# A change to a kernel

A Trainium2 kernel in raw Bass for eight cores. Each change is traced through the code before it is run; then its result is given, and at the end why.

## The inputs

From the reference program:

~~~python
D_MODEL = 1024
BATCH = 8
SEQ = 2048
DEPTH = 2
DEC_BATCH = 128
DEC_SEQ = 4
PAST_LEN = 16384
PAGE_SIZE = 128
N_MIXERS = 2
N_RET_LAYERS = (DEPTH + 1) // 2
N_SWA_LAYERS = DEPTH // 2
RET_HEADS = 4
RET_DK = 256
RET_DV = 512
RET_CHUNK = 128
SWA_Q_HEADS = 16
SWA_KV_HEADS = 4
SWA_GROUP = SWA_Q_HEADS // SWA_KV_HEADS
SWA_HEAD_DIM = 64
WINDOW = 128
SWA_BLOCK = 128
ROPE_THETA = 10000.0
D_FF = -(-8 * D_MODEL // (3 * 256)) * 256
EPS = 1e-6
kernel_name = "retnet_swa_sink_hybrid_step"
F32 = jnp.float32
def setup_inputs(seed: int = 0) -> dict:
    key = jax.random.key(seed)
    ks = jax.random.split(key, 16)
    nrm = lambda k, shape, scale: jax.random.normal(k, shape, F32) * scale
    ret_in_w = 2 * RET_HEADS * RET_DK + 2 * RET_HEADS * RET_DV
    swa_in_w = (SWA_Q_HEADS + 2 * SWA_KV_HEADS) * SWA_HEAD_DIM
    buf = min(WINDOW, PAST_LEN)
    return {
        "x_prompt": nrm(ks[0], (BATCH, SEQ, D_MODEL), 1.0),
        "x_sample": nrm(ks[1], (DEC_BATCH, DEC_SEQ, D_MODEL), 1.0),
        "state_ret": nrm(ks[2], (N_RET_LAYERS, DEC_BATCH, RET_HEADS, RET_DK, RET_DV), 0.3),
        "cache_swa_k": nrm(ks[3], (N_SWA_LAYERS, DEC_BATCH, buf, SWA_KV_HEADS, SWA_HEAD_DIM), 1.0),
        "cache_swa_v": nrm(ks[4], (N_SWA_LAYERS, DEC_BATCH, buf, SWA_KV_HEADS, SWA_HEAD_DIM), 1.0),
        "norm_mix": 1.0 + nrm(ks[5], (DEPTH, D_MODEL), 0.02),
        "norm_ffn": 1.0 + nrm(ks[6], (DEPTH, D_MODEL), 0.02),
        "w_ret_in": nrm(ks[7], (N_RET_LAYERS, D_MODEL, ret_in_w), D_MODEL ** -0.5),
        "w_ret_out": nrm(ks[8], (N_RET_LAYERS, RET_HEADS * RET_DV, D_MODEL), (RET_HEADS * RET_DV) ** -0.5),
        "w_swa_in": nrm(ks[9], (N_SWA_LAYERS, D_MODEL, swa_in_w), D_MODEL ** -0.5),
        "w_swa_out": nrm(ks[10], (N_SWA_LAYERS, SWA_Q_HEADS * SWA_HEAD_DIM, D_MODEL), (SWA_Q_HEADS * SWA_HEAD_DIM) ** -0.5),
        "swa_q_norm": 1.0 + nrm(ks[11], (N_SWA_LAYERS, SWA_HEAD_DIM), 0.02),
        "swa_k_norm": 1.0 + nrm(ks[12], (N_SWA_LAYERS, SWA_HEAD_DIM), 0.02),
        "swa_sinks": nrm(ks[13], (N_SWA_LAYERS, SWA_Q_HEADS), 1.0),
        "w_ffn_in": nrm(ks[14], (DEPTH, D_MODEL, 2 * D_FF), D_MODEL ** -0.5),
        "w_ffn_out": nrm(ks[15], (DEPTH, D_FF, D_MODEL), D_FF ** -0.5),
    }
~~~

## The kernel

This version passes the check below. Parts that the changes do not touch are left out, as marked.

~~~python
from contextlib import ExitStack
import itertools
import numpy as np
import concourse.bass as bass
import concourse.mybir as mybir
from concourse.bass_utils import run_bass_kernel_spmd
F32 = mybir.dt.float32
BF16 = mybir.dt.bfloat16
AF = mybir.ActivationFunctionType
ALU = mybir.AluOpType
AX = mybir.AxisListType
ENGS = ("pe", "act", "dve", "pool", "sp")
D = 1024
SEQ = 2048
NT = 16
NS = 64
NB = 16
TS = 4
PAST = 16384
RH, RDK, RDV = 4, 256, 512
QH, KVH, HD = 16, 4, 64
DFF = 2816
NU = DFF // 128
EPS = 1e-6
TOKS = SEQ + NS
LOOK = {"pe": 48, "act": 32, "dve": 32, "pool": 24, "sp": 24}
WINDOW = {"pe": 4000, "act": 4000, "dve": 4000, "pool": 4000, "sp": 1500}
LAT = {"pe": 0.28, "act": 0.12, "dve": 0.12, "pool": 0.15, "sp": 0.1}
SAME = {"pe": 0.0, "act": 0.06, "dve": 0.06, "pool": 0.1, "sp": 0.0}
TBL_PEN = 120
EPS_T = 0.05
RESERVE = 2
AHEAD = 12
DMA_RATE = 190e3
class Op:
    __slots__ = ("eng", "emit", "deps", "idx", "sig", "sigcnt", "slot", "cnt", "is_dma", "waits", "pre_slot_wait", "seq", "dur", "tbl", "reg", "vbs", "fin", "st",
                 "know", "prio", "nbytes")
    def __init__(self, eng, emit):
        self.eng = eng
        self.emit = emit
        self.deps = []
        self.idx = -1
        self.sig = False
        self.sigcnt = 0
        self.slot = None
# ... lines 46 to 70 left out
class PV:
# ... lines 72 to 79 left out
    def rearrange(self, pat, **kw):
        f = self.fn
        return PV(self.vb, lambda b: f(b).rearrange(pat, **kw))
    def unsqueeze(self, d):
        f = self.fn
        return PV(self.vb, lambda b: f(b).unsqueeze(d))
    def broadcast_to(self, shp):
        f = self.fn
        return PV(self.vb, lambda b: f(b).broadcast_to(shp))
# ... lines 89 to 92 left out
class Prog:
# ... lines 94 to 96 left out
        self.last_w = {}
        self.readers = {}
        self.slot_cnt = {}
        self.stack = ExitStack()
# ... lines 101 to 108 left out
    def sbuf(self, name, shape, dtype):
        return self.stack.enter_context(self.nc.sbuf_tensor(name, list(shape), dtype))
    def psum(self, name, shape, dtype):
        return self.stack.enter_context(self.nc.psum_tensor(name, list(shape), dtype))
# ... lines 113 to 115 left out
    def _first_touch(self, k, deps):
        n = self._name(k)
        ks = self.keys_of.setdefault(n, set())
# ... lines 119 to 132 left out
    def _track(self, op, reads, writes):
        deps = op.deps
# ... lines 135 to 153 left out
    def op(self, eng, emit, reads=(), writes=(), after=(), dur=0.3, tbl=None):
# ... lines 155 to 161 left out
        vs = {}
# ... lines 163 to 171 left out
    def dma(self, eng, out, in_, slot, reads=(), writes=(), new_gen=True, after=(), **kw):
        def emit(e, out=out, in_=in_, kw=kw):
            return e.dma_start(out=out, in_=in_, **kw)
        o = Op(eng, emit)
        o.is_dma = True
        self.nseq += 1
        o.seq = self.nseq
        o.prio = self.nseq + self.bias
        nb = 4
        for d_ in out.shape:
            nb *= d_
        o.nbytes = nb
        o.idx = len(self.ops[eng])
        self.ops[eng].append(o)
        o.deps.extend(after)
        c = self.slot_cnt.get(slot, 0)
        if new_gen:
            o.pre_slot_wait = c
        o.slot = slot
        o.cnt = c + 1
        self.slot_cnt[slot] = c + 1
        self._track(o, reads, writes)
        return o
# ... lines 195 to 221 left out
    def schedule(self):
# ... lines 223 to 228 left out
        for o in sorted(allops, key=lambda x: x.seq):
# ... lines 230 to 239 left out
            for d in ds.values():
                succ[id(d)].append((o, o.is_dma and d.is_dma and d in extra and d not in o.deps and o.pre_slot_wait == 0))
# ... lines 242 to 280 left out
        def decide(e):
# ... lines 282 to 294 left out
            for p, sq, i in few:
# ... lines 296 to 322 left out
                key = (q, k2, sq)
# ... lines 324 to 328 left out
        while done < total:
# ... lines 330 to 392 left out
            for s_, issue_only in succ[id(o)]:
                k = id(s_)
                tt = st + 0.1 if issue_only else (fin if s_.eng != e or o.is_dma else t_eng[e] + SAME[e])
# ... lines 396 to 407 left out
    def build(self, resched=True):
# ... lines 409 to 415 left out
        while moved:
            moved = False
            for e in ENGS:
                ops = self.ops[e]
                kn = known[e]
                while ptr[e] < len(ops):
# ... lines 422 to 445 left out
                    for k, v in sorted(need.items(), key=lambda kv: -(via[kv[0]].seq if kv[0] in via else 0)):
# ... lines 447 to 449 left out
                        o.waits.append((k, v))
                        if k[0] == "eng":
                            self.ops[k[1]][v].sig = True
                            src = self.ops[k[1]][v].know
                        else:
                            src = via[k].know if k in via else None
# ... lines 456 to 475 left out
        for e in ENGS:
            self.sems[e] = self.stack.enter_context(nc.semaphore("s_" + e))
        for s in self.slot_cnt:
            self.slot_sems[s] = self.stack.enter_context(nc.semaphore("d_" + str(s)))
# ... lines 480 to 516 left out
def build_consts():
# ... lines 518 to 531 left out
    qrow = np.zeros((RH, 128 + NS), np.float32)
    tt = np.tile(np.arange(TS, dtype=np.float32), NB)
# ... lines 534 to 537 left out
    kcol = np.zeros((128, 2 * RH), np.float32)
# ... lines 539 to 546 left out
    sdec = np.zeros((NS, RH, NS), np.float32)
# ... lines 548 to 571 left out
class Builder:
# ... lines 573 to 579 left out
        self.P = Prog(nc)
        self.din = {}
        self.dout = {}
        self.uid = 0
    def inp(self, name, shape):
        self.din[name] = self.nc.dram_tensor(name, list(shape), F32, kind="ExternalInput").ap()
        return self.din[name]
    def outp(self, name, shape):
        self.dout[name] = self.nc.dram_tensor(name, list(shape), F32, kind="ExternalOutput").ap()
        return self.dout[name]
    def init_mem(self, total_f32):
        self.R = self.P.sbuf("R", [128, total_f32], F32)
        self.R_total = total_f32 * 4
        self.live = {}
# ... lines 594 to 606 left out
        self.live[name] = (off, size)
# ... lines 608 to 641 left out
        for d_ in ap.shape[1:]:
            n *= d_
        return n
    def mm(self, out, lhsT, rhs, start, stop, reads, writes):
        return self.P.op("pe", lambda e: e.matmul(real(out), lhsT=lhsT, rhs=rhs, start=start, stop=stop), reads, writes,
                         dur=max(0.029, self._fsz(out) * 0.000422))
    def tr(self, out, in_, ident, reads, writes):
        return self.P.op("pe", lambda e: e.transpose(out=real(out), in_=in_, identity=ident), reads, writes, dur=0.06)
    _TBL = {"Silu": "silu", "Sqrt": "sqrt", "Exp": "exp", "Ln": "exp"}
    def act(self, out, in_, func, reads, writes, **kw):
        tbl = self._TBL.get(getattr(func, "name", str(func)).split(".")[-1])
        return self.P.op("act", lambda e: e.activation(out=real(out), in_=real(in_), func=func, **kw), reads, writes,
                         dur=(0.38 if "accum_out" in kw else 0.19) + self._fsz(out) * 0.000833, tbl=tbl)
    def _vd(self, out, eng):
        return 0.25 + self._fsz(out) * 0.0022 if eng == "pool" else 0.15 + self._fsz(out) * 0.00104
    def tt(self, out, in0, in1, op, reads, writes, eng="dve"):
        return self.P.op(eng, lambda e: e.tensor_tensor(out=out, in0=real(in0), in1=real(in1), op=op), reads, writes, dur=self._vd(out, eng))
    def ts(self, out, in0, s1, s2, op0, op1, reads, writes, eng="dve"):
# ... lines 660 to 664 left out
    def stt(self, out, in0, scalar, in1, op0, op1, reads, writes, eng="dve"):
        return self.P.op(eng, lambda e: e.scalar_tensor_tensor(out=out, in0=real(in0), scalar=scalar, in1=real(in1), op0=op0, op1=op1), reads, writes,
                         dur=self._vd(out, eng))
    def cp(self, out, in_, reads, writes, eng="dve"):
# ... lines 669 to 671 left out
    def memset(self, ap, val, writes, eng="dve"):
# ... lines 673 to 678 left out
    def bank(self, n=1, pin=False):
        vid = len(self.P.vb_of)
        vb = VBank(vid, n, pin)
        self.P.vb_of[vid] = vb
        return (vb, 0), [("ps", vid, j) for j in range(n)]
    def psf(self, i, n=1):
        vb, j = i
        PS = self.PS
        return PV(vb, lambda b: PS[:, b + j:b + j + n, :].rearrange("p a b -> p (a b)"))
    def psb(self, i):
        vb, j = i
        PS = self.PS
        return PV(vb, lambda b: PS[:, b + j, :].bitcast(BF16))
# ... lines 692 to 695 left out
class Mega(Builder):
    def plan_weights(self):
# ... lines 698 to 701 left out
        def rowpiece(name, w, r0, nchunk):
            pieces.append((name, [nchunk, D], w[r0:r0 + nchunk * 128, :].rearrange("(c p) n -> p c n", p=128)))
        wri, wro = d["w_ret_in"], d["w_ret_out"]
        only = self.only
        for h in range(RH if "ret" in only else 0):
            colpiece(f"rq{h}", wri, h * RDK, RDK)
            colpiece(f"rk{h}", wri, RH * RDK + h * RDK, RDK)
            colpiece(f"rv{h}", wri, 2 * RH * RDK + h * RDV, RDV)
            colpiece(f"rg{h}", wri, 2 * RH * RDK + RH * RDV + h * RDV, RDV)
            rowpiece(f"ro{h}", wro, h * RDV, RDV // 128)
        def ffn(l):
            wi, wo = d[f"w_ffn_in{l}"], d[f"w_ffn_out{l}"]
            u0 = 0
            for gi, G in enumerate(FFN_GROUPS):
                colpiece(f"fg{l}_{gi}", wi, u0 * 128, G * 128)
                colpiece(f"fu{l}_{gi}", wi, DFF + u0 * 128, G * 128)
                rowpiece(f"fo{l}_{gi}", wo, u0 * 128, G)
# ... lines 719 to 721 left out
        if "swa" in only:
            for j in range(3):
                colpiece(f"si{j}", d["w_swa_in"], j * 512, 512)
            rowpiece("so", d["w_swa_out"], 0, 8)
        if "ffn1" in only:
            ffn(1)
        self.W = {}
        self.wkey = {}
# ... lines 730 to 736 stand in the diff
                ptr = 0
            ev = [x for x in live if not (ptr + n <= x[0] or x[0] + x[1] <= ptr)]
            live = [x for x in live if x not in ev]
            live.append((ptr, n, name))
            v = self.WA[:, ptr:ptr + n].rearrange("p (a b) -> p a b", a=shp[0])
# ... lines 742 to 752 stand in the diff
            w = self.P.last_w.get(key)
            rs = self.P.readers.get(key, [])
            assert op.deps is not None
            op.deps.extend(rs)
            if w is not None:
                op.deps.append(w)
# ... lines 759 to 768 stand in the diff
        self.norm_ctx = {}
    def rsq(self, out, in_, n, keys):
        self.ts(in_, in_, EPS, None, ALU.add, None, keys, keys, eng="pool")
        self.tt(out, in_, self.mhalf[0:n, :].broadcast_to(list(in_.shape)), ALU.pow, keys + ["mhalf"], keys, eng="pool")
    def norm_tile(self, gi, t, part="ab"):
        n = 128 if t < NT else NS
        if "a" in part:
            i = self.norm_cnt % 2
            self.norm_cnt += 1
            self.norm_ctx[t] = i
            hb, hk = self.hbs[i], f"hb{i}"
            st = self.nst[:, i, :]
            sk = ("nst", i)
            xk = ("X", t)
            x = self.X[0:n, t, :]
            self.act(hb[0:n, :], x, AF.Square, [xk], [hk, sk], scale=D ** -0.5, accum_out=st[0:n, 0:1])
            self.rsq(st[0:n, 1:2], st[0:n, 0:1], n, [sk])
            self.act(hb[0:n, :], x, AF.Copy, [xk, sk], [hk], scale=st[0:n, 1:2])
        if "b" in part:
            i = self.norm_ctx.pop(t)
            hb, hk = self.hbs[i], f"hb{i}"
            bi, bk = self.bank()
            pb = self.psb(bi).rearrange("p (a b) -> p a b", a=8)
            for c in range(8):
                self.tr(pb[:, c, 0:n], hb[0:n, c * 128:(c + 1) * 128], self.ident[0:n, 0:n], [hk, "ident"], bk)
            self.tt(self.HT[:, :, t * 128:t * 128 + n], pb[:, :, 0:n], self.gainT[:, gi, :].unsqueeze(2).broadcast_to([128, 8, n]), ALU.mult,
                    bk + ["gainT"], [("HT", t)])
    def retention(self, next_norm):
        P = self.P
        lg = _ret_lg()
        g128 = [float(np.exp(np.float32(128.0) * lg[h])) for h in range(RH)]
        g4 = [float(np.exp(np.float32(4.0) * lg[h])) for h in range(RH)]
        A = self.alloc
        rcos, rsin = self.rcos, self.rsin
# ... lines 803 to 810 stand in the diff
        ta = A("ta", [512], F32); tb = A("tb", [512], F32)
        vc = [A(f"vc{i}", [512], BF16) for i in range(2)]; sg4 = A("sg4", [4, 512], BF16)
        sTm = [A(f"sTm{i}", [128], BF16) for i in range(2)]
        ktok = [A(f"ktok{i}", [256], BF16) for i in range(2)]
        gated = A("gated", [512], BF16); oTg = A("oTg", [4, 128], BF16)
        Sf = A("Sf", [2, 512], F32); Sb = A("Sb", [2, 512], BF16)
        rst = A("rst", [2, 4], F32)
        qr_s = A("qr_s", [2, NS], BF16); kr_s = A("kr_s", [2, NS], BF16); qd_s = A("qd_s", [2, NS], BF16)
        v_s = A("v_s", [512], BF16); sg_s = A("sg_s", [512], BF16); ktok_s = A("ktok_s", [256], BF16)
        sTm_s = A("sTm_s", [NS], BF16)
        qpad = [A(f"qpad{i}", [2, NS], BF16) for i in range(2)]
        kpad = [A(f"kpad{i}", [256], BF16) for i in range(2)]
        S0 = [A(f"S0_{i}", [2, 512], F32) for i in range(2)]
        S0b = A("S0b", [2, 512], BF16)
        for i in range(2):
            self.memset(qpad[i], 0.0, [f"qpad{i}"])
        HT, X, ident = self.HT, self.X, self.ident
        state, ss_out, sp_out = self.din["state"], self.dout["ss_out"], self.dout["sp_out"]
        gcnt = [0]
        pend_nb = []
        def rope(ps_i, keys, n, tok0, out, outkey, scale):
# ... lines 832 to 842 stand in the diff
            w = self.W[wname]
            for oc in range(2):
                for dc in range(8):
                    self.mm(self.psf((bi[0], bi[1] + oc))[:, 0:n], w[:, dc, oc * 128:(oc + 1) * 128], HT[:, dc, tok0:tok0 + n],
                            dc == 0, dc == 7, [self.wkey[wname]] + htkeys, [bk[oc]])
            return bi, bk
        def proj_tm(wname, n, tok0, htkeys):
            bi, bk = self.bank(1)
            w = self.W[wname]
            for dc in range(8):
                self.mm(self.psf(bi)[0:n, :], HT[:, dc, tok0:tok0 + n], w[:, dc, :], dc == 0, dc == 7,
                        [self.wkey[wname]] + htkeys, bk)
            return bi, bk
        def gn_elem(n, o_bank, o_keys, sgbuf, sgkey):
            i = gcnt[0] % 2
            gcnt[0] += 1
            r_ = rst[:, i, :]; rk = ("rst", i)
            self.act(gated[0:n, :], self.psf(o_bank)[0:n, :], AF.Square, o_keys, ["gated", rk], scale=RDV ** -0.5, accum_out=r_[0:n, 0:1])
            self.rsq(r_[0:n, 2:3], r_[0:n, 0:1], n, [rk])
            self.stt(gated[0:n, :], self.psf(o_bank)[0:n, :], r_[0:n, 2:3], sgbuf[0:n, :], ALU.mult, ALU.mult,
                     o_keys + [rk, sgkey], ["gated"])
        def gn_tr(n):
            ti, tk = self.bank()
            pb = self.psb(ti).rearrange("p (a b) -> p a b", a=8)
            for ec in range(4):
                self.tr(pb[:, ec, 0:n], gated[0:n, ec * 128:(ec + 1) * 128], ident[0:n, 0:n], ["gated", "ident"], tk)
            self.act(oTg[:, :, 0:n], pb[:, 0:4, 0:n], AF.Copy, tk, ["oTg"])
        def gn_out(h, n, xt):
            yi, yk = self.bank(2)
            wo = self.W[f"ro{h}"]
            for hf in range(2):
                for ec in range(4):
                    self.mm(self.psf((yi[0], yi[1] + hf))[0:n, :], oTg[:, ec, 0:n], wo[:, ec, hf * 512:(hf + 1) * 512], ec == 0, ec == 3,
                            ["oTg", self.wkey[f"ro{h}"]], [yk[hf]])
            xv = X[0:n, xt, :]
            self.tt(xv, xv, self.psf(yi, 2)[0:n, :], ALU.add, [("X", xt)] + yk, [("X", xt)])
            if h == RH - 1 and "nonext" not in self.dbg:
                if n == 128:
                    next_norm(xt, "a")
                    pend_nb.append(xt)
                else:
                    next_norm(xt)
        for h in range(RH):
            P.dma("sp", decT, c["c_decT"][:, h, :], slot="c2", writes=["decT"])
# ... lines 887 to 920 stand in the diff
            for s in range(4):
                tok0 = s * 512
                htk = [("HT", 4 * s + i) for i in range(4)]
                qb = qr[s % 2]; kb = kr[s % 2]; qbk = f"qr{s % 2}"; kbk = f"kr{s % 2}"
                bi, bk = proj_fm(f"rq{h}", 512, tok0, htk)
                rope(bi, bk, 512, tok0, qb, qbk, 1.0)
                bi, bk = proj_fm(f"rk{h}", 512, tok0, htk)
                rope(bi, bk, 512, tok0, kb, kbk, 1.0 / 16.0)
# ... lines 929 to 934 stand in the diff
                    t0 = cidx * 128
                    hk1 = [("HT", cidx)]
                    i2 = cidx % 2
                    qdb = qd[i2]; qdk = f"qd{i2}"
                    stb = sTm[i2]; stk = f"sTm{i2}"
                    ktb = ktok[i2]; ktk = f"ktok{i2}"
                    vcb = vc[i2]; vck = f"vc{i2}"
# ... lines 942 to 944 left out
                    s0k = f"S0_{r}"; qpk = f"qpad{r}"; kpk = f"kpad{r}"
                    ti, tk = self.bank()
                    pb = self.psb(ti).rearrange("p (a b) -> p a b", a=8)
                    for hf in range(2):
                        self.tr(pb[:, hf, :], kb[:, hf, c0:c0 + 128], ident, [kbk, "ident"], tk)
                    self.act(ktb, pb[:, 0:2, :].rearrange("p a b -> p (a b)"), AF.Copy, tk + ["kcol"], [ktk], scale=kcol[:, h:h + 1])
                    self.act(S0b.rearrange("p a b -> p (a b)"), S0[r].rearrange("p a b -> p (a b)"), AF.Copy, [s0k], ["S0b"])
                    self.cp(qpad[r][:, :, 4 * b:4 * b + 4], qd_s[:, :, 4 * b:4 * b + 4], ["qd_s"], [qpk])
                    self.ts(kpad[r][0:NS, :], ktok_s[0:NS, :], rowmask[0:NS, b:b + 1], None, ALU.mult, None, ["ktok_s", "rowmask"], [kpk])
                    bi, bk = proj_tm(f"rv{h}", 128, t0, hk1)
                    self.act(vcb, self.psf(bi), AF.Copy, bk, [vck])
                    ui, uk = self.bank(2)
                    for hf in range(2):
                        self.mm(self.psf((ui[0], ui[1] + hf)), ktb[:, hf * 128:(hf + 1) * 128], vcb, True, True, [ktk, vck], [uk[hf]])
                    Sfv = Sf.rearrange("p a b -> p (a b)")
                    self.stt(Sfv, Sfv, g128[h], self.psf(ui, 2), ALU.mult, ALU.add, ["Sf"] + uk, ["Sf"])
# ... lines 961 to 974 left out
                    si, sk_ = self.bank()
# ... lines 976 to 1010 left out
    def ffn(self, l, last, next_norm=None):
        P = self.P
        A = self.alloc
# ... lines 1014 to 1018 left out
        HT, X = self.HT, self.X
        tiles = [(s * 512, 512, [("HT", 4 * s + i) for i in range(4)]) for s in range(4)] + [(SEQ, NS, [("HT", NT)])]
        ng = len(FFN_GROUPS)
        uidx = 0
        for gi, G in enumerate(FFN_GROUPS):
            wg, wu, wo = self.W[f"fg{l}_{gi}"], self.W[f"fu{l}_{gi}"], self.W[f"fo{l}_{gi}"]
            kg, ku, ko = self.wkey[f"fg{l}_{gi}"], self.wkey[f"fu{l}_{gi}"], self.wkey[f"fo{l}_{gi}"]
            for si, (tok0, n, htk) in enumerate(tiles):
                ab = aT[si % 2]; abk = f"aT{t}{si % 2}"
                for u in range(G):
                    sb = sgl[uidx % 2]; sbk = f"sgl{t}{uidx % 2}"
                    uidx += 1
                    g2_, gk2 = self.bank(2)
                    gi_, gk = g2_, gk2[0:1]
                    ui_, uk = (g2_[0], 1), gk2[1:2]
                    for dc in range(8):
                        self.mm(self.psf(gi_)[:, 0:n], wg[:, dc, u * 128:(u + 1) * 128], HT[:, dc, tok0:tok0 + n], dc == 0, dc == 7,
                                [kg] + htk, gk)
                    for dc in range(8):
                        self.mm(self.psf(ui_)[:, 0:n], wu[:, dc, u * 128:(u + 1) * 128], HT[:, dc, tok0:tok0 + n], dc == 0, dc == 7,
                                [ku] + htk, uk)
                    self.act(sb[:, 0:n], self.psf(gi_)[:, 0:n], AF.Silu, gk, [sbk])
                    self.tt(ab[:, u, 0:n], sb[:, 0:n], self.psf(ui_)[:, 0:n], ALU.mult, [sbk] + uk, [(abk, u)])
                pend_norm = []
                for tt_ in range((n + 127) // 128):
                    m = min(128, n - tt_ * 128)
                    xt = (tok0 // 128 + tt_) if tok0 < SEQ else NT
                    yi, yk = self.bank(2)
                    for hf in range(2):
                        for u in range(G):
# ... lines 1049 to 1055 stand in the diff
                        if xt < NT:
                            P.dma("sp", self.dout["yp"][xt * 128:(xt + 1) * 128, :], xv, slot="yo", reads=[("X", xt)], new_gen=False)
                        else:
# ... lines 1059 to 1064 stand in the diff
        c = self.din
        scos = A("scos", [NT + 1, 32], F32); ssin = A("ssin", [NT + 1, 32], F32)
        gq = A("gq", [2, 64], F32)
        esink = A("esink", [16], F32); esinkp = A("esinkp", [16], F32)
        ones = A("ones", [128], BF16)
        P.dma("sp", scos, c["c_scos"][:, :, :], slot="c0", writes=["scos"])
        P.dma("sp", ssin, c["c_ssin"][:, :, :], slot="c1", writes=["ssin"])
        P.dma("sp", gq[:, 0, :], c["swa_q_norm"][0:1, :].partition_broadcast(128), slot="c5", writes=[("gq", 0)])
        P.dma("sp", gq[:, 1, :], c["swa_k_norm"][0:1, :].partition_broadcast(128), slot="c8", writes=[("gq", 1)])
        P.dma("sp", esink, c["swa_sinks"][0:1, :].partition_broadcast(128), slot="c6", writes=["esink"])
        for hk_ in range(4):
            for hf in range(2):
                for g_ in range(2):
                    hd = 4 * hk_ + 2 * g_ + hf
                    col = hk_ * 4 + hf * 2 + g_
                    P.dma("sp", esinkp[:, col:col + 1], c["swa_sinks"][0:1, hd:hd + 1].partition_broadcast(128), slot="c7",
                          writes=[("esinkp", col)], new_gen=False)
        self.memset(ones, 1.0, ["ones"])
        self.swa_c = (scos, ssin, gq, esink, esinkp, ones)
    def swa(self, next_norm):
        P = self.P
        A = self.alloc
        c = self.din
        HT, X, ident = self.HT, self.X, self.ident
        scos, ssin, gq, esink, esinkp, ones = self.swa_c
        band, cmask, nmask = self.band, self.cmask, self.nmask
# ... lines 1091 to 1109 left out
        wso, kso = self.W["so"], self.wkey["so"]
# ... lines 1111 to 1160 left out
        def front_tr(n_, fr):
# ... lines 1162 to 1166 left out
            ti, tk = self.bank()
            pb = self.psb(ti).rearrange("p (a b) -> p a b", a=8)
# ... lines 1169 to 1171 left out
            ti, tk = self.bank()
            pb = self.psb(ti).rearrange("p (a b) -> p a b", a=8)
# ... lines 1174 to 1176 left out
        def scores(n_, hk_):
# ... lines 1178 to 1182 left out
            si, sk_ = self.bank(2)
# ... lines 1184 to 1189 left out
            src = self.psf(si, 2).rearrange("p (h x) -> p h x", h=2)[:, :, 0:w_].rearrange("p h (k x) -> p h k x", k=nkb)
# ... lines 1191 to 1221 left out
        def o_tr(n_):
            ti, tk = self.bank()
            pb = self.psb(ti).rearrange("p (a b) -> p a b", a=8)
            for cc in range(8):
                self.tr(pb[:, cc, :], o_n[:, 2 * cc:2 * cc + 2, :].rearrange("p a b -> p (a b)"), ident, [("o_n", cc // 4), "ident"], tk)
            self.act(oT, pb, AF.Copy, tk, ["oT"])
        def o_mm(n_):
            yi, yk = self.bank(2)
            for hf in range(2):
                for cc in range(8):
                    self.mm(self.psf((yi[0], hf)), oT[:, cc, :], wso[:, cc, hf * 512:(hf + 1) * 512], cc == 0, cc == 7, ["oT", kso], [yk[hf]])
            xv = X[:, n_, :]
            self.tt(xv, xv, self.psf(yi, 2), ALU.add, [("X", n_)] + yk, [("X", n_)])
            next_norm(n_, "a")
        for n_ in range(nblk):
            if n_ == 0:
                front_tr(0, front(128, 0, [("HT", 0)], 0, mk_vdst(0), False))
            fr = None
            for pr in range(2):
                scores(n_, 2 * pr)
                scores(n_, 2 * pr + 1)
                if pr == 0 and n_ + 1 < nblk:
                    fr = front(128, (n_ + 1) * 128, [("HT", n_ + 1)], n_ + 1, mk_vdst(n_ + 1), n_ + 1 == NT - 1)
                pvmm(n_, 2 * pr)
                pvmm(n_, 2 * pr + 1)
            if fr is not None:
                front_tr(n_ + 1, fr)
            o_tr(n_)
            o_mm(n_)
# ... lines 1251 to 1258 stand in the diff
        pn = A("pn", [16, NS], BF16)
        kc = [A(f"kc{i}", [256], F32) for i in range(2)]; vcc = [A(f"vcc{i}", [256], F32) for i in range(2)]
        kcd = A("kcd", [4, 2, 64], BF16); vcd = [A(f"vcd{i}", [4, 2, 64], BF16) for i in range(2)]
        kTc = A("kTc", [4, 128], BF16); pc = [A(f"pc{i}", [16, TS], BF16) for i in range(2)]
        def vdst_s(ps, bk):
            self.act(vfs[0:NS, :], ps[0:NS, 256:512], AF.Copy, bk, ["vfs"])
            self.act(vdn[0:NS], ps[0:NS, 256:512].rearrange("p (a b) -> p a b", a=4).unsqueeze(2).broadcast_to([NS, 4, 2, 64]), AF.Copy,
                     bk, ["vdn"])
        q_r, qrk, kdup, kdk = front(NS, SEQ, [("HT", NT)], NT, vdst_s, True)
        self.free("qa", "qb_", "sq", "tabs0", "tabs1", "sst")
        dsb = A("dsb", [16, NS], F32); o_sn = A("o_sn", [16, NS], BF16)
        for b in range(NB):
            P.dma("sp", ks_out[b, 124:128, :], kf[4 * b:4 * b + 4, :], slot="kso2", reads=["kf"], new_gen=False)
            P.dma("sp", vs_out[b, 124:128, :], vfs[4 * b:4 * b + 4, :], slot="vso2", reads=["vfs"], new_gen=False)
        ti, tk = self.bank()
        pb = self.psb(ti).rearrange("p (a b) -> p a b", a=8)
        for cc in range(8):
            self.tr(pb[:, cc, 0:NS], q_r[0:NS, 2 * cc:2 * cc + 2, :].rearrange("p a b -> p (a b)"), ident[0:NS, 0:NS], [qrk, "ident"], tk)
        self.act(qT_s, pb[:, :, 0:NS], AF.Copy, tk, ["qT_s"])
        ti, tk = self.bank()
        pb = self.psb(ti).rearrange("p (a b) -> p a b", a=8)
        for hk_ in range(4):
            self.tr(pb[:, hk_, 0:NS], kdup[0:NS, hk_, :, :].rearrange("p a b -> p (a b)"), ident[0:NS, 0:NS], [kdk, "ident"], tk)
        self.act(kTd_s, pb[:, 0:4, 0:NS], AF.Copy, tk, ["kTd_s"])
        si, sk_ = self.bank(2)
        for hf in range(2):
# ... lines 1285 to 1308 left out
        for b in range(NB):
# ... lines 1310 to 1317 left out
            ti, tk = self.bank()
            pb = self.psb(ti).rearrange("p (a b) -> p a b", a=8)
# ... lines 1320 to 1322 left out
            si, sk_ = self.bank(2)
# ... lines 1324 to 1328 left out
            pc4 = pcb.rearrange("p (k h g) t -> p k h (g t)", k=4, h=2)
            for hf in range(2):
                self.act(pc4[:, :, hf, :], self.psf((si[0], si[1] + hf))[:, 0:32].rearrange("p (k x) -> p k x", k=4), AF.Exp, [sk_[hf]], [pck],
                         scale=HD ** -0.5)
# ... lines 1333 to 1346 left out
        for hk_ in range(4):
            sl = slice(hk_ * 256, (hk_ + 1) * 256)
            self.tt(o_sn[:, 4 * hk_:4 * hk_ + 4, :].rearrange("p x (b t) -> p b x t", t=TS),
                    oacc[:, sl].rearrange("p (b x t) -> p b x t", x=4, t=TS), dsf[:, sl].rearrange("p (b x t) -> p b x t", x=4, t=TS),
                    ALU.mult, [ok_[hk_ // 2], "dsb"], ["o_sn"])
        xv = X[0:NS, NT, :]
        for hf2 in range(2):
            yi, yk = self.bank(2)
            for hf in range(2):
                idx = 0
                for hk_ in range(4):
                    for g_ in range(2):
                        cch = 2 * hk_ + g_
                        lh = o_sn[hf * 64:(hf + 1) * 64, hk_ * 4 + hf * 2 + g_, :]
                        self.mm(self.psf((yi[0], yi[1] + hf))[0:NS, :], lh, wso[hf * 64:(hf + 1) * 64, cch, hf2 * 512:(hf2 + 1) * 512],
                                idx == 0, idx == 7, ["o_sn", kso], [yk[hf]])
                        idx += 1
            xh = xv[:, hf2 * 512:(hf2 + 1) * 512]
            for hf in range(2):
                self.tt(xh, xh, self.psf((yi[0], yi[1] + hf))[0:NS, :], ALU.add, [("X", NT), yk[hf]], [("X", NT)])
        next_norm(NT)
        self.free("scos", "ssin", "gq", "esink", "esinkp", "ones",
                  "q_r0", "kdup0", "kdup1", "kf",
                  "vfs", "vdn", "qT_s", "kTd_s", "pn", "kc0", "kc1", "vcc0", "vcc1", "kcd", "vcd0", "vcd1", "kTc", "pc0", "pc1",
                  "dsb", "o_sn")
    def build(self, consts):
# ... lines 1373 to 1379 stand in the diff
        for k, v in consts.items():
            inp(k, v.shape)
        outp("yp", [SEQ, D]); outp("ys", [NS, D]); outp("sp_out", [RH, RDK, RDV]); outp("ss_out", [NB, RH, RDK, RDV])
        outp("kp", [128, 256]); outp("vp", [128, 256]); outp("ks", [NB, 128, 256]); outp("vs", [NB, 128, 256])
        st = self.stage
        if isinstance(st, (set, frozenset, tuple, list)):
            self.only = set(st)
# ... lines 1387 to 1390 left out
        self.X = self.alloc("Xbuf", [NT + 1, D], F32)
        self.HT = self.alloc("HTbuf", [8, TOKS], BF16)
        self.WA = self.alloc("WAbuf", [W_ELEMS], BF16)
        self.ident = self.alloc("ident", [128], BF16)
        self.mhalf = self.alloc("mhalf", [1], F32)
        self.memset(self.mhalf, -0.5, ["mhalf"])
        P.dma("pool", self.ident, self.din["c_ident"][:, :], slot="cid", writes=["ident"])
        self.band = self.alloc("band", [2, 128], BF16)
        self.cmask = self.alloc("cmask", [TS], BF16)
# ... lines 1400 to 1419 stand in the diff
            self.retention(nn(1))
        else:
            self.free("rcos", "rsin")
            for t in allt:
                self.norm_tile(1, t)
        if "dumpx" in self.dbg:
            for t in range(NT):
                P.dma("sp", self.dout["yp"][t * 128:(t + 1) * 128, :], self.X[:, t, :], slot="yo", reads=[("X", t)], new_gen=False)
# ... lines 1428 to 1431 left out
        else:
            for t in allt:
                self.norm_tile(2, t)
        if "swa" in only:
            self.swa(nn(3))
        else:
            for t in allt:
                self.norm_tile(3, t)
# ... lines 1440 to 1449 left out
        m = Mega(stage=stage)
        nc = m.build(consts)
        _CACHE[stage] = (nc, consts)
    return _CACHE[stage]
def kernel(x_prompt, x_sample, state_ret, cache_swa_k, cache_swa_v, norm_mix, norm_ffn,
           w_ret_in, w_ret_out, w_swa_in, w_swa_out, swa_q_norm, swa_k_norm, swa_sinks,
           w_ffn_in, w_ffn_out, _stage=99):
# ... lines 1457 to 1463 stand in the diff
    }
    shared.update(consts)
    in_maps = []
    for c in range(8):
        m = dict(shared)
        m["xp"] = f(x_prompt[c])
        m["xs"] = f(x_sample[NB * c:NB * (c + 1)]).reshape(NS, D)
        m["state"] = f(state_ret[0, NB * c:NB * (c + 1)])
        m["ck"] = f(cache_swa_k[0, NB * c:NB * (c + 1)]).reshape(NB, 128, 256)
        m["cv"] = f(cache_swa_v[0, NB * c:NB * (c + 1)]).reshape(NB, 128, 256)
        in_maps.append(m)
    res = run_bass_kernel_spmd(nc, in_maps, core_ids=list(range(8)))
    rs = res.results
    y_p = np.stack([r["yp"] for r in rs], 0).astype(np.float32)
    y_s = np.concatenate([r["ys"].reshape(NB, TS, D) for r in rs], 0).astype(np.float32)
    st_p = np.stack([r["sp_out"] for r in rs], 0)[None].astype(np.float32)
    st_s = np.concatenate([r["ss_out"] for r in rs], 0)[None].astype(np.float32)
    k_p = np.stack([r["kp"].reshape(128, KVH, HD) for r in rs], 0)[None].astype(np.float32)
    v_p = np.stack([r["vp"].reshape(128, KVH, HD) for r in rs], 0)[None].astype(np.float32)
    k_s = np.concatenate([r["ks"].reshape(NB, 128, KVH, HD) for r in rs], 0)[None].astype(np.float32)
    v_s = np.concatenate([r["vs"].reshape(NB, 128, KVH, HD) for r in rs], 0)[None].astype(np.float32)
    return (y_p, y_s, st_p, st_s, k_p, v_p, k_s, v_s)
~~~

## The check

Each version is built for the chip and then run in the instruction-level simulator with its race detector on. The run must end, and the outputs must be finite and agree with the reference within bounds. A version can fail by a data race, a semaphore race, a deadlock, NaN or inf, wrong values, a read of memory that it has not written, or a refusal by the build. The simulator fills memory that was never written with NaN and refuses most reads of bytes that still belong to an earlier tile.

## Change 1, to the kernel above

~~~diff
--- before.py
+++ after.py
@@ -730,7 +730,8 @@
         live = []
         ptr = 0
         self.evictions = []
-        prev_w = None
+        prev_w = []
+        self.wop = {}
         for i, (name, shp, src) in enumerate(pieces):
             n = int(np.prod(shp))
             if ptr + n > W_ELEMS:
@@ -742,11 +743,32 @@
             self.W[name] = v
             key = ("W", name)
             self.wkey[name] = key
-            op = self.P.dma("pool", v, src, slot=("w", i % 8), writes=[key], after=([prev_w] if prev_w is not None else []))
-            prev_w = op
+            op = self.P.dma("pool", v, src, slot=("w", i % 8), writes=[key], after=prev_w[-2:-1])
+            prev_w.append(op)
+            self.wop[name] = op
+            if i == 1:
+                self.load_rope(0)
+            elif i == 3:
+                self.load_rope(4, prev_w[2:3])
+            elif i == 4:
+                self.load_rope(1, prev_w[3:4])
+            elif i == 5:
+                self.load_rope(2, prev_w[4:5])
+                self.load_rope(3, prev_w[4:5])
+            elif i == 7:
+                self.load_late(prev_w[6:7])
             for x in ev:
                 self.evictions.append((op, x[2]))
             ptr += n
+    def load_rope(self, s, after=()):
+        a, n = s * 512, 512 if s < 4 else NS
+        for buf, nm in ((self.rcos, "rcos"), (self.rsin, "rsin")):
+            self.P.dma("pool", buf[:, a:a + n], self.din["c_" + nm][:, a:a + n], slot=("pc", nm, s), writes=[(nm, s)], after=after)
+    def load_late(self, after):
+        d = self.din
+        self.P.dma("pool", self.band, d["c_band"][:, :, :], slot="pc2", writes=["band"], after=after)
+        self.P.dma("pool", self.cmask, d["c_cmask"][:, :], slot="pc3", writes=["cmask"], after=after)
+        self.P.dma("pool", self.nmask[0:NS], d["c_nmask"][:, :], slot="pc4", writes=["nmask"], after=after)
     def resolve_evictions(self):
         for op, name in self.evictions:
             key = ("W", name)
@@ -759,10 +781,7 @@
     def norm_setup(self):
         P = self.P
         self.gainT = self.alloc("gainT", [4, 8], F32)
-        srcs = [("norm_mix", 0), ("norm_ffn", 0), ("norm_mix", 1), ("norm_ffn", 1)]
-        for i, (nm, l) in enumerate(srcs):
-            P.dma("sp", self.gainT[:, i, :], self.din[nm][l:l + 1, :].rearrange("o (c p) -> p (o c)", p=128), slot="gT",
-                  writes=["gainT"], new_gen=False, allow_slow_non_contiguous=True)
+        P.dma("sp", self.gainT, self.din["norms"][:, :, :], slot="gT", writes=["gainT"])
         self.hbs = [self.alloc(f"hb{i}", [D], BF16) for i in range(2)]
         self.nst = self.alloc("nst", [2, 4], F32)
         self.norm_cnt = 0
@@ -803,8 +822,6 @@
         decT = A("decT", [128], F32); qrow = A("qrow", [128 + NS], F32); kcol = A("kcol", [2 * RH], F32)
         sdec = A("sdec", [NS], F32); rowmask = A("rowmask", [NB], F32)
         c = self.din
-        P.dma("sp", kcol, c["c_kcol"][:, :], slot="c4", writes=["kcol"])
-        P.dma("sp", rowmask[0:NS], c["c_rowmask"][:, :], slot="c6", writes=["rowmask"])
         qr = [A(f"qr{i}", [2, 512], BF16) for i in range(2)]
         kr = [A(f"kr{i}", [2, 512], BF16) for i in range(2)]
         qd = [A(f"qd{i}", [2, 128], BF16) for i in range(2)]
@@ -832,11 +849,11 @@
             x1 = self.psf(ps_i)[:, 0:n]; x2 = self.psf((ps_i[0], ps_i[1] + 1))[:, 0:n]
             cs = rcos[:, tok0:tok0 + n]; sn = rsin[:, tok0:tok0 + n]
             a = ta[:, 0:n]; b_ = tb[:, 0:n]
-            self.stt(a, x1, scale, cs, ALU.mult, ALU.mult, [keys[0], "rcos"], ["ta"])
-            self.stt(b_, x2, scale, sn, ALU.mult, ALU.mult, [keys[1], "rsin"], ["tb"])
+            self.stt(a, x1, scale, cs, ALU.mult, ALU.mult, [keys[0], ("rcos", tok0 // 512)], ["ta"])
+            self.stt(b_, x2, scale, sn, ALU.mult, ALU.mult, [keys[1], ("rsin", tok0 // 512)], ["tb"])
             self.tt(out[:, 0, 0:n], a, b_, ALU.subtract, ["ta", "tb"], [outkey])
-            self.stt(a, x2, scale, cs, ALU.mult, ALU.mult, [keys[1], "rcos"], ["ta"])
-            self.stt(b_, x1, scale, sn, ALU.mult, ALU.mult, [keys[0], "rsin"], ["tb"])
+            self.stt(a, x2, scale, cs, ALU.mult, ALU.mult, [keys[1], ("rcos", tok0 // 512)], ["ta"])
+            self.stt(b_, x1, scale, sn, ALU.mult, ALU.mult, [keys[0], ("rsin", tok0 // 512)], ["tb"])
             self.tt(out[:, 1, 0:n], a, b_, ALU.add, ["ta", "tb"], [outkey])
         def proj_fm(wname, n, tok0, htkeys):
             bi, bk = self.bank(2)
@@ -887,34 +904,45 @@
             P.dma("sp", qrow, c["c_qrow"][:, h, :], slot="c3", writes=["qrow"])
             P.dma("sp", sdec[0:NS], c["c_sdec"][:, h, :], slot="c5", writes=["sdec"])
             if h == 0:
-                self.norm_tile(0, NT)
+                P.dma("sp", kcol, c["c_kcol"][:, :], slot="c4", writes=["kcol"])
+                P.dma("sp", rowmask[0:NS], c["c_rowmask"][:, :], slot="c6", writes=["rowmask"])
+                self.load_x(NT, after=[self.wop["rv0"]])
+                for t in range(4, 8):
+                    self.load_x(t, after=[self.wop["rv0"]])
                 for t in range(NT if "normup" in self.dbg else 4):
                     self.norm_tile(0, t)
-            st_keys = [("HT", NT)]
-            bi, bk = proj_fm(f"rq{h}", NS, SEQ, st_keys)
-            rope(bi, bk, NS, SEQ, qr_s, "qr_s", 1.0)
-            bi, bk = proj_fm(f"rk{h}", NS, SEQ, st_keys)
-            rope(bi, bk, NS, SEQ, kr_s, "kr_s", 1.0 / 16.0)
-            self.tt(qd_s, qr_s, qrow[:, 128:128 + NS].unsqueeze(1).broadcast_to([128, 2, NS]), ALU.mult, ["qr_s", "qrow"], ["qd_s"])
-            bi, bk = proj_tm(f"rv{h}", NS, SEQ, st_keys)
-            self.act(v_s[0:NS, :], self.psf(bi)[0:NS, :], AF.Copy, bk, ["v_s"])
-            bi, bk = proj_tm(f"rg{h}", NS, SEQ, st_keys)
-            self.act(sg_s[0:NS, :], self.psf(bi)[0:NS, :], AF.Silu, bk, ["sg_s"])
-            ti, tk = self.bank()
-            pb = self.psb(ti).rearrange("p (a b) -> p a b", a=8)
-            for hf in range(2):
-                self.tr(pb[0:NS, hf, :], kr_s[:, hf, :], ident, ["kr_s", "ident"], tk)
-            self.act(ktok_s[0:NS, :], pb[0:NS, 0:2, :].rearrange("p a b -> p (a b)"), AF.Copy, tk + ["kcol"], ["ktok_s"],
-                     scale=kcol[0:NS, RH + h:RH + h + 1])
-            si, sk_ = self.bank()
-            for hf in range(2):
-                self.mm(self.psf(si)[0:NS, 0:NS], kr_s[:, hf, :], qr_s[:, hf, :], hf == 0, hf == 1, ["kr_s", "qr_s"], sk_)
-            self.tt(sTm_s[0:NS, :], self.psf(si)[0:NS, 0:NS], sdec[0:NS, :], ALU.mult, sk_ + ["sdec"], ["sTm_s"])
-            osi, osk = self.bank(1, True)
-            self.mm(self.psf(osi)[0:NS, :], sTm_s[0:NS, :], v_s[0:NS, :], True, False, ["sTm_s", "v_s"], osk)
+                self.norm_tile(0, NT)
+            def sample_pre():
+                st_keys = [("HT", NT)]
+                bi, bk = proj_fm(f"rq{h}", NS, SEQ, st_keys)
+                rope(bi, bk, NS, SEQ, qr_s, "qr_s", 1.0)
+                bi, bk = proj_fm(f"rk{h}", NS, SEQ, st_keys)
+                rope(bi, bk, NS, SEQ, kr_s, "kr_s", 1.0 / 16.0)
+                self.tt(qd_s, qr_s, qrow[:, 128:128 + NS].unsqueeze(1).broadcast_to([128, 2, NS]), ALU.mult, ["qr_s", "qrow"], ["qd_s"])
+                bi, bk = proj_tm(f"rv{h}", NS, SEQ, st_keys)
+                self.act(v_s[0:NS, :], self.psf(bi)[0:NS, :], AF.Copy, bk, ["v_s"])
+                bi, bk = proj_tm(f"rg{h}", NS, SEQ, st_keys)
+                self.act(sg_s[0:NS, :], self.psf(bi)[0:NS, :], AF.Silu, bk, ["sg_s"])
+                ti, tk = self.bank()
+                pb = self.psb(ti).rearrange("p (a b) -> p a b", a=8)
+                for hf in range(2):
+                    self.tr(pb[0:NS, hf, :], kr_s[:, hf, :], ident, ["kr_s", "ident"], tk)
+                self.act(ktok_s[0:NS, :], pb[0:NS, 0:2, :].rearrange("p a b -> p (a b)"), AF.Copy, tk + ["kcol"], ["ktok_s"],
+                         scale=kcol[0:NS, RH + h:RH + h + 1])
+                si, sk_ = self.bank()
+                for hf in range(2):
+                    self.mm(self.psf(si)[0:NS, 0:NS], kr_s[:, hf, :], qr_s[:, hf, :], hf == 0, hf == 1, ["kr_s", "qr_s"], sk_)
+                self.tt(sTm_s[0:NS, :], self.psf(si)[0:NS, 0:NS], sdec[0:NS, :], ALU.mult, sk_ + ["sdec"], ["sTm_s"])
+                osi, osk = self.bank(1, True)
+                self.mm(self.psf(osi)[0:NS, :], sTm_s[0:NS, :], v_s[0:NS, :], True, False, ["sTm_s", "v_s"], osk)
+                return osi, osk
             for b in range(2):
                 P.dma("sp", S0[b % 2], state[b, h].rearrange("(c p) e -> p c e", p=128), slot=("s0", b % 2),
-                      writes=[f"S0_{b % 2}"])
+                      writes=[f"S0_{b % 2}"], after=[self.wop["rv0"]])
+            if h == 0:
+                for t in range(8, NT):
+                    self.load_x(t, after=[self.wop["rg0" if t < 12 else "ro0"]])
+                self.wop["rq1"].deps.append(self.P.last_w[("X", NT - 1)])
             self.memset(Sf, 0.0, ["Sf"])
             self.memset(Sb, 0.0, ["Sb"])
             prev = None
@@ -929,6 +957,8 @@
                 for cc in range(4):
                     bi, bk = proj_tm(f"rg{h}", 128, tok0 + cc * 128, [("HT", 4 * s + cc)])
                     self.act(sg4[:, cc, :], self.psf(bi), AF.Silu, bk, [("sg4", cc)])
+                if s == 0:
+                    osi, osk = sample_pre()
                 for cc in range(4):
                     cidx = s * 4 + cc
                     c0 = cc * 128
@@ -1049,7 +1079,7 @@
                             self.mm(self.psf((yi[0], yi[1] + hf))[0:m, :], ab[:, u, tt_ * 128:tt_ * 128 + m], wo[:, u, hf * 512:(hf + 1) * 512],
                                     u == 0, u == G - 1, [(abk, u), ko], [yk[hf]])
                     xv = X[0:m, xt, :]
-                    self.tt(xv, xv, self.psf(yi, 2)[0:m, :], ALU.add, [("X", xt)] + yk, [("X", xt)])
+                    self.mark = self.tt(xv, xv, self.psf(yi, 2)[0:m, :], ALU.add, [("X", xt)] + yk, [("X", xt)])
                     if next_norm is not None and gi == ng - 1:
                         pend_norm.append(xt)
                     if last and gi == ng - 1:
@@ -1059,6 +1089,9 @@
                             P.dma("sp", self.dout["ys"][:, :], xv, slot="yo", reads=[("X", xt)], new_gen=False)
                 for xt in pend_norm:
                     next_norm(xt)
+            if l == 0 and gi == 0:
+                P.dma("sp", self.dout["ks"][:, 0:124, :], self.din["ck"][:, 4:128, :], slot="kso", after=[self.mark])
+                P.dma("sp", self.dout["vs"][:, 0:124, :], self.din["cv"][:, 4:128, :], slot="vso", after=[self.mark])
     def swa_consts(self):
         P = self.P
         A = self.alloc
@@ -1251,8 +1284,6 @@
             next_norm(n_, "b")
         ck, cv = c["ck"], c["cv"]
         ks_out, vs_out = self.dout["ks"], self.dout["vs"]
-        P.dma("sp", ks_out[:, 0:124, :], ck[:, 4:128, :], slot="kso")
-        P.dma("sp", vs_out[:, 0:124, :], cv[:, 4:128, :], slot="vso")
         self.free("vf", "vaug0", "vaug1", "vaug2", "qT0", "qT1", "kTd0", "kTd1", "kTd2", "pT0", "pT1", "o_n", "oT", "dn")
         vfs = A("vfs", [256], F32); vdn = A("vdn", [4, 2, 64], BF16)
         qT_s = A("qT_s", [8, NS], BF16); kTd_s = A("kTd_s", [4, NS], BF16)
@@ -1373,7 +1404,7 @@
         P = self.P
         inp, outp = self.inp, self.outp
         inp("xp", [SEQ, D]); inp("xs", [NS, D]); inp("state", [NB, RH, RDK, RDV]); inp("ck", [NB, 128, 256]); inp("cv", [NB, 128, 256])
-        inp("norm_mix", [2, D]); inp("norm_ffn", [2, D])
+        inp("norms", [128, 4, 8])
         inp("w_ret_in", [D, 6144]); inp("w_ret_out", [2048, D]); inp("w_swa_in", [D, 1536]); inp("w_swa_out", [D, D])
         inp("swa_q_norm", [1, 64]); inp("swa_k_norm", [1, 64]); inp("swa_sinks", [1, 16])
         inp("w_ffn_in0", [D, 2 * DFF]); inp("w_ffn_in1", [D, 2 * DFF]); inp("w_ffn_out0", [DFF, D]); inp("w_ffn_out1", [DFF, D])
@@ -1400,20 +1431,18 @@
         self.nmask = self.alloc("nmask", [NS], BF16)
         self.rcos = self.alloc("rcos", [TOKS], BF16)
         self.rsin = self.alloc("rsin", [TOKS], BF16)
-        cdin = self.din
-        P.dma("pool", self.rcos, cdin["c_rcos"][:, :], slot="pc0", writes=["rcos"])
-        P.dma("pool", self.rsin, cdin["c_rsin"][:, :], slot="pc1", writes=["rsin"])
-        P.dma("pool", self.band, cdin["c_band"][:, :, :], slot="pc2", writes=["band"])
-        P.dma("pool", self.cmask, cdin["c_cmask"][:, :], slot="pc3", writes=["cmask"])
-        P.dma("pool", self.nmask[0:NS], cdin["c_nmask"][:, :], slot="pc4", writes=["nmask"])
-        P.dma("sp", self.X[0:NS, NT, :], self.din["xs"][:, :], slot=("x", NT), writes=[("X", NT)])
-        xl = []
-        for t in range(NT):
-            xl.append(P.dma("sp", self.X[:, t, :], self.din["xp"][t * 128:(t + 1) * 128, :], slot=("x", t), writes=[("X", t)],
-                            after=([xl[t - 4]] if t >= 4 else [])))
+        self.norm_setup()
+        xl = [None] * (NT + 1)
+        def load_x(t, after=()):
+            if t < NT:
+                xl[t] = P.dma("sp", self.X[:, t, :], self.din["xp"][t * 128:(t + 1) * 128, :], slot=("x", t), writes=[("X", t)], after=after)
+            else:
+                xl[t] = P.dma("sp", self.X[0:NS, NT, :], self.din["xs"][:, :], slot=("x", NT), writes=[("X", NT)], after=after)
+        self.load_x = load_x
+        for t in range(4):
+            load_x(t)
         self.plan_weights()
         only = self.only
-        self.norm_setup()
         nn = lambda gi, le=False: (lambda t, part="ab": self.norm_tile(gi, t, part))
         allt = list(range(NT)) + [NT]
         if "ret" in only:
@@ -1457,7 +1486,7 @@
     nc, consts = _get_program(_stage)
     f = lambda a: np.ascontiguousarray(np.asarray(a, dtype=np.float32))
     shared = {
-        "norm_mix": f(norm_mix), "norm_ffn": f(norm_ffn),
+        "norms": f(np.stack([norm_mix[0], norm_ffn[0], norm_mix[1], norm_ffn[1]], 0).reshape(4, 8, 128).transpose(2, 0, 1)),
         "w_ret_in": f(w_ret_in[0]), "w_ret_out": f(w_ret_out[0]), "w_swa_in": f(w_swa_in[0]), "w_swa_out": f(w_swa_out[0]),
         "swa_q_norm": f(swa_q_norm), "swa_k_norm": f(swa_k_norm), "swa_sinks": f(swa_sinks),
         "w_ffn_in0": f(w_ffn_in[0]), "w_ffn_in1": f(w_ffn_in[1]), "w_ffn_out0": f(w_ffn_out[0]), "w_ffn_out1": f(w_ffn_out[1]),
~~~

### Trace

1. Diff, in order.
 - `plan_weights`: `prev_w` becomes a list, each weight DMA waits on `prev_w[-2:-1]`, and `self.wop` is new. The rope tables and band/cmask/nmask loads are issued from inside the loop.
 - `load_rope(s)`: ten DMAs into column pieces of `rcos`/`rsin`, keys `("rcos", s)`, slots `("pc", nm, s)`. `load_late`: slots pc2 to pc4.
 - `norm_setup`: one DMA into `gainT` from the new input `norms`.
 - `retention`: kcol/rowmask loads move to h == 0, and `rope` reads the piece keys. X loads 4 to 16 move here. The sample prologue becomes `sample_pre()`, called at s == 0. S0 loads gain a dependency, and `rq1` gains one on the X[15] load.
 - `ffn`: `self.mark`, and the `ks`/`vs` bulk copies move here from `swa`.
 - `build`: `norms` input, X loads 0 to 3 only, `norm_setup` before `plan_weights`. Host: `norms` packed.

2. Weight chain. At i = 0 the list is empty, so `after=[]`. At i = 1 its length is 1 and `[-2:-1]` is empty. At i = 2 it gives `prev_w[0]`, and at i = 5 (`rq1`) it gives `prev_w[3]` (`rg0`). So two loads overlap. Can they share a semaphore? The slot is `("w", i % 8)`, so neighbours differ, and the ninth load (i = 8) reuses slot 0 with `new_gen` true, hence `pre_slot_wait = c` = 1. The Trainium skill (DMA page) warns against two DMAs in flight on one semaphore; this wait is what prevents it. Do overlapping loads touch shared bytes? Each has its own `ptr` range, and where a range is reused, `ev` records the evicted piece and `resolve_evictions` adds its readers and last writer to the new load's dependencies. The protection does not use the old serial chain.

3. Piece order: rq0, rk0, rv0, rg0, ro0, rq1, rk1, rv1. The append precedes the `if`, so at i == 3 `prev_w[2:3]` is rv0, at i == 4 `[3:4]` is rg0, at i == 5 `[4:5]` is ro0, and at i == 7 `[6:7]` is rk1. None is empty or self-referring.

4. Rope coverage. s = 0..3 give columns 0–511, 512–1023, 1024–1535 and 1536–2047. s = 4 gives a = 2048, n = 64, ending at 2112 = TOKS. Readers use `tok0 // 512`: 0..3 for prompt blocks, and SEQ // 512 = 4 for samples. All five are written, and the planning code runs before `retention` is traced. The destination is bf16 and the source F32; the cast needs the GpSimd queue, and the issuing engine is "pool", as the DMA page requires. Does freeing "rcos" find tuple keys? `("gq", 0)` and `("esinkp", col)` are already freed under "gq" and "esinkp", so tuple keys fold to their first element. `rcos` and `rsin` are allocated before `plan_weights`.

5. gainT. The old layout was gainT[p, i, c] = row_i[c·128 + p], rows mix0, ffn0, mix1, ffn1. The new host array stacks the same four rows, reshapes to (4, 8, 128) and transposes (2, 0, 1), giving [128, 4, 8] with element [p, i, c] = row_i[c·128 + p]. Identical. `inp("norms", [128, 4, 8])` matches and f32 goes to f32. `norm_setup` allocates gainT, hb and nst after rcos/rsin as before, since `plan_weights` allocates nothing in the printed lines. Addresses stay put.

6. X loads. Tiles 0–3 load in `build`. In `retention` NT and 4–7 follow, then `norm_tile(0, t)` for 0–3 and `norm_tile(0, NT)`. Each read comes after its writer in trace order. Tiles 8–15 are issued before `for s`. The norms of tiles 4–15 are in left-out lines; they cannot stand in the printed stretch before `for s`, so in the default path they follow these loads. The `normup` path would read early, but only under a debug flag.

7. Cycle question: `rq1` was traced earlier, yet now depends on the X[15] load. X[15] depends on ro0, ro0 on rv0, rv0 on rq0. `rq1` depends on rg0, which depends on rk0. Nothing leads back to rq1. Does the builder tolerate a dependency on a later-traced op? `resolve_evictions` already appends later readers to earlier weight loads, and `build` walks `while moved` over all engines. Could the queues block each other in issue order? sp reaches X[15] after decT, qrow, sdec, kcol, rowmask, X and S0 loads, which wait only for rv0, rg0 or ro0, all ahead of rq1. The pool queue reaches ro0 without X[15]. Rope pieces 2 and 3 are traced behind rq1 but need only ro0, and X[15] does not need them. `last_w[("X", 15)]` is the load itself, because the append stands right after the X loads. No wait loop appears.

8. `sample_pre`. It is called in s == 0 after the `sg4` loop and before the cc loop. The first consumers, `self.cp(qpad[r]..., qd_s...)` and the kpad `ts` on `ktok_s`, stand in that cc loop at cidx 0, after their writers. `osi, osk` are returned and assigned in the enclosing scope, so later lines see them. The body is unchanged: start=True into a pinned bank, with transposes and projections in other banks. In h = 1 its writes to `v_s`, `sg_s` and `qr_s` come later than before, which only relaxes reuse; key tracking orders them after the h = 0 readers. `sdec` and `qrow` are loaded at the top of each h and `kcol`/`rowmask` at h == 0 before use. The bank pinned here lives for less of the trace than before.

9. S0: the added `after` list only adds a wait on rv0, complete long before h = 1. The slot and the `S0_` key stay, so WAR against the previous head remains tracked.

10. Bulk cache copies. They write ks/vs rows 0–123; the later per-sample DMAs write `124:128`. These are disjoint DRAM bytes, so no order is required. Slots "kso" and "vso" each have one use and differ from "kso2"/"vso2". `self.mark` is set by `tt`, which returns `self.P.op(...)`; the end of `op` is left out, but `mm`, `act` and `tt` all hand its result back. The condition l == 0, gi == 0 issues them once. The old placement had no dependency, so no wait disappears with it.

11. Names and counts. The `cdin` definition goes with its visible users. The semaphore change is +8: ten rope slots replace two. With 17 x, 8 w, 5 engine and a few dozen others, this stays within the 256 on the core, of which some are reserved.

12. Weighing. The riskiest new edge is `self.wop["rq1"].deps.append(...)`, closed by the chain X[15] → ro0 → rv0, which never passes rq1. The riskiest new reads are the rope pieces, closed by `tok0 // 512` matching s = 0..4. What stays unseen includes the scheduler body and the return of `op`. The forecast is a pass.

Verdict before the run: it passes the check (chance of passing: 87 in 100).

### Result

The version failed with a data race.

~~~text
RaceCondition: Single-core race (core 0)
WRITE(R) without proper synchronization with prior op READ(R) which is PE instruction #5535, but this WRITE is only synchronized with PE instructions through #5492. The current op is SDMA packets on SWDGE queue 0 (qPoolDynamic) engines 0,1,2,3,4,5,6,7,8,9,10,11,12,13,14,15 (#53 on engine 0).
Prior Instruction I-6383 :  PE Matmult out=[dt.float32@PS_set+1536:[[4096, 128], [1, 512]]] in=[dt.bfloat16@R_set+39040:[[106300, 128], [1, 512]], dt.bfloat16@R_set+72192:[[106300, 128], [1, 128]]] start_tensor_calc=False stop_tensor_calc=False tile_size=(128, 128) tile_position=(0, 0) 
Current Instruction I-18650 :  PL DMACopy out=[dt.bfloat16@R_set+72192:[[106300, 128], [512, 8], [1, 512]]] in=[dt.float32@w_swa_in_set+1024:[[1536, 128], [196608, 8], [1, 512]]] queue=qPoolDynamic mode=Copy oob_is_err=True cce_op=AluOpType.bypass single_packet=False ant_dge_precooked=False  update:S[d_('w', 0)]+=16
~~~

## Trying a fix

The WRITE is a Pool load of `w_swa_in` from column 1024, so piece `si2`, eight runs of 512 at R offset 72192. The READ is PE #5535, with a 128-wide stationary slice at 72192; the load is ordered only after PE #5492. With `X` and `HT` likely first in R, `HT` starts at 34816, so 39040 is `dc` = 2 and the old piece starts at least 256 elements below 72192. `si1`, just below, therefore overlaps it first, and `live = [x for x in live if x not in ev]` drops the whole piece. `si2` records no eviction of its tail. The old chain made `si2` wait for `si1`; `after=prev_w[-2:-1]` removed that, against step 2. A repair can keep partly covered pieces in `live`; restoring the chain would undo the overlap of loads.

~~~diff
--- before.py
+++ after.py
@@ -738,5 +738,5 @@
                 ptr = 0
             ev = [x for x in live if not (ptr + n <= x[0] or x[0] + x[1] <= ptr)]
-            live = [x for x in live if x not in ev]
+            live = [x for x in live if x[0] < ptr or x[0] + x[1] > ptr + n]
             live.append((ptr, n, name))
             v = self.WA[:, ptr:ptr + n].rearrange("p (a b) -> p a b", a=shp[0])
~~~

A piece now leaves `live` only when one new range covers it whole, so `si2` takes the old piece's readers and writer into its dependencies, and later loads do likewise. Stale pieces may add waits on readers that are already ordered earlier; these point backwards and should close no loop. Addresses and semaphore counts stay as they were. The remaining risk is a second fault later in the run, behind the first report; a pass is the likelier outcome. Chance of passing: 88 in 100.

The patched version passed the check.

The run confirms that keeping partly covered pieces in `live` removes the race; the patched version was not run on a chip. It cures the fault: each load again waits for the readers of the bytes it replaces. Waits on stale entries repeat order that the overwriting loads already carry. The overlap of loads stays, and no other printed place needs mending. The position of `HT` rests on left-out allocator lines, as "likely" says.

## Why change 1 failed

A load must wait for the readers of all bytes it replaces, whichever piece overwrote the rest of the old one; the rule comes from `resolve_evictions`. Before the change, `after=([prev_w] ...)` supplied the missing wait, because the previous load had itself waited for those readers. A chip could be harmed: the Trainium skill's architecture page calls unsynchronised concurrent access to the same memory a real hazard, and weights could change under a matmul.

The trace in hindsight. Step 2 went wrong where it closed with "The protection does not use the old serial chain." It took `ev` to hold every old piece under the new range, without running the list past one partial overlap. The printed widths and loops give unequal sizes: 2048 elements per partition for rq and rk, 4096 for rv, rg, ro and each si, and G·1024 for each FFN piece. In a wrapping buffer, boundaries of old and new pieces need not coincide, so a straddled piece was to be expected. Asking what the removed wait on the immediately preceding load had carried would have shown the readers of that piece.

Step 12 then named the `rq1` edge and the rope pieces as the riskiest places, so the weakened chain was not weighed again there. The indices in steps 3 and 4 and the chain in step 7 hold.

To carry over. When a change loosens a serial chain of loads into a ring buffer, run the overlap bookkeeping through an old piece that two new pieces share, and check that the second is still ordered after the old readers, by its own waits or through the first.
